# A change to a kernel

A Trainium2 kernel in raw Bass for eight cores. Each change is traced through the code before it is run; then its result is given, and at the end why.

## The inputs

From the reference program:

~~~python
D_MODEL = 1024
BATCH = 4
SEQ = 8192
DEPTH = 2
A_WIDTH = D_MODEL // 2
CONV_WIDTH = 3
B_WIDTH = D_MODEL // 2
POOL_WINDOWS = (2, 4, 8, 16)
B_GROUPS = len(POOL_WINDOWS)
B_GROUP_DIM = B_WIDTH // B_GROUPS
EVEN_IN = 4 * A_WIDTH + 2 * B_WIDTH
EVEN_MIX = A_WIDTH + B_WIDTH
C_WIDTH = D_MODEL
C_HEADS = 8
C_HEAD_DIM = C_WIDTH // C_HEADS
CHUNK = 128
ODD_IN = 3 * C_WIDTH
N_EVEN = (DEPTH + 1) // 2
N_ODD = DEPTH // 2
EPS = 1e-6
def setup_inputs(seed: int = 0) -> dict:
    key = jax.random.key(seed)
    ks = jax.random.split(key, 16)
    f32 = jnp.float32
    nrm = lambda k, shape, s: jax.random.normal(k, shape, f32) * s
    return {
        "x": nrm(ks[0], (BATCH, SEQ, D_MODEL), 1.0),
        "pre_norm": 1.0 + nrm(ks[1], (DEPTH, D_MODEL), 0.05),
        "post_norm": 1.0 + nrm(ks[2], (DEPTH, D_MODEL), 0.05),
        "even_w_in": nrm(ks[3], (N_EVEN, D_MODEL, EVEN_IN), D_MODEL ** -0.5),
        "even_conv_w": nrm(ks[4], (N_EVEN, CONV_WIDTH, A_WIDTH), CONV_WIDTH ** -0.5),
        "even_pool_w": nrm(ks[5], (N_EVEN, B_GROUPS, B_GROUP_DIM, B_GROUP_DIM), B_GROUP_DIM ** -0.5),
        "even_pool_scale": 1.0 + nrm(ks[6], (N_EVEN, B_WIDTH), 0.1),
        "even_w_out": nrm(ks[7], (N_EVEN, EVEN_MIX, D_MODEL), EVEN_MIX ** -0.5),
        "odd_w_in": nrm(ks[8], (N_ODD, D_MODEL, ODD_IN), D_MODEL ** -0.5),
        "odd_ln_g": 1.0 + nrm(ks[9], (N_ODD, C_WIDTH), 0.05),
        "odd_ln_b": nrm(ks[10], (N_ODD, C_WIDTH), 0.02),
        "odd_w_s": nrm(ks[11], (N_ODD, C_HEADS, CHUNK, CHUNK), CHUNK ** -0.5),
        "odd_b_s": 1.0 + nrm(ks[12], (N_ODD, C_HEADS, CHUNK), 0.1),
        "odd_w_out": nrm(ks[13], (N_ODD, C_WIDTH, D_MODEL), C_WIDTH ** -0.5),
    }
~~~

## The kernel

This version passes the check below. Parts that the changes do not touch are left out, as marked.

~~~python
import numpy as np
import concourse.bass as bass
import concourse.mybir as mybir
from concourse.bass_utils import run_bass_kernel_spmd
from contextlib import ExitStack
F32 = mybir.dt.float32
BF16 = mybir.dt.bfloat16
AF = mybir.ActivationFunctionType
ALU = mybir.AluOpType
NCORES = 8
D = 1024
T = 512
NT = 8
NB = 2 * NT
HAL = 16
EPS = 1e-6
RD = 1.0 / 32
NA = 112
NA2 = 384
RING = 6
NPE = 2
def layer_of(k):
    return 0 if k < NT else 1
def _order():
    st = [("ldp", 0, 0), ("ldp", 0, 1), ("ldp", 0, 2), ("ldp", 0, 3), ("ldp", -1, 0),
          ("sq", 0, 0), ("var", 0, 0), ("w0", 0, 0), ("sq", 0, 1), ("var", 0, 1), ("pre", 0, 0), ("sq", 0, 2), ("var", 0, 2),
          ("pre", 0, 1), ("tr", 0, 0), ("w0", 0, 1), ("sq", 0, 3), ("var", 0, 3), ("tr", 0, 1), ("pre", 0, 2),
          ("pre", 0, 3), ("tr", 0, 2), ("tr", 0, 3), ("wx", 0, 0), ("plw", 0, 0), ("w0", 0, 3),
          ("sq", -1, 0), ("var", -1, 0), ("pre", -1, 0), ("w0", 0, 4), ("w0", 0, 2), ("wx", 0, 1), ("w0", 0, 6), ("w0", 0, 7)]
    for k in range(NB):
        p, n = k - 1, k + 1
        last = n == NB
        def nxt(*kinds):
            return [] if last else [(kind, n, i) for kind, i in kinds]
        def prv(*kinds):
            return [] if p < 0 else [(kind, p, i) for kind, i in kinds]
        head = []
        if k >= 2:
            head += [("st", k - 2, 3)]
        head += nxt(("ldp", 2), ("ldp", 3))
        mid1 = prv(("st", 0), ("ldr", 2))
        mid2 = prv(("st", 1), ("ldr", 3))
        mid2 += [("ldr", k, 0), ("ldr", k, 1)]
        if k + 2 < NB:
            mid2 += [("ldp", k + 2, 0), ("ldp", k + 2, 1)]
        mid3 = prv(("st", 2))
        if k == 1:
            head = [("ldr", 0, 0), ("ldr", 0, 1), ("ldp", 2, 0), ("ldp", 2, 1), ("ldp", 2, 2), ("ldp", 2, 3)]
        def out(u):
            return prv(("out", u), ("pvar", u))
        if k == 0:
            st += [("A", 0, 0), ("tr", -1, 0), ("fold", 0, 0), ("ldp", 1, 0), ("ldp", 1, 1), ("w0", 0, 5), ("wx", 0, 2)]
            st += [("A", 0, 1), ("A", -1, 0), ("A", -1, 1), ("conv", 0, 0), ("conv", 0, 1), ("w0", 0, 9), ("w0", 0, 10)]
            st += [("B", -1, 0), ("B", 0, 0), ("ldp", 1, 2), ("ldp", 1, 3), ("fold", 0, 1)]
            st += [("sq", 1, 0), ("var", 1, 0), ("sq", 1, 1), ("var", 1, 1), ("w0", 0, 8), ("wx", 0, 3), ("w0", 0, 11)]
            st += [("A", 0, 2), ("A", -1, 2), ("pre", 1, 0), ("pre", 1, 1), ("conv", 0, 2), ("B", -1, 1), ("B", 0, 1)]
            st += [("fold", 0, 2), ("sq", 1, 2), ("var", 1, 2), ("sq", 1, 3), ("var", 1, 3), ("wout0", 0, 0)]
            st += [("A", 0, 3), ("A", -1, 3), ("pre", 1, 2), ("pre", 1, 3), ("tr", 1, 0), ("tr", 1, 1), ("B", -1, 2), ("fold", 0, 3)]
            st += [("tr", 1, 2), ("tr", 1, 3), ("conv", 0, 3)]
            st += [("B", 0, 2), ("B", -1, 3), ("B", 0, 3)]
        elif layer_of(k) == 0:
            st += head
            st += [("A", k, 0)] + nxt(("sq", 0), ("sq", 1))
            st += [("B", k, 0)] + prv(("out", 0)) + nxt(("ssum", 0), ("var", 0)) + prv(("pvar", 0)) + [("conv", k, 0)]
            st += prv(("pst", 0)) + mid1
            st += [("A", k, 1)] + nxt(("pre", 0), ("pre", 1)) + [("conv", k, 1)]
            st += prv(("out", 1), ("pvar", 1)) + nxt(("sq", 2)) + prv(("pst", 1)) + mid2
            if k == 2:
                st += [("mask", 2, 0)]
            if k == NT - 1:
                st += [("wuz", k, h) for h in range(3)]
            st += [("B", k, 1)] + nxt(("sq", 3), ("tr", 0))
            st += [("A", k, 2)] + nxt(("ssum", 1), ("var", 1), ("tr", 1))
            st += prv(("out", 2), ("pvar", 2)) + [("conv", k, 2)] + [("setup1", 2, 0), ("setup2", 2, 0)] * (k == 2)
            st += prv(("pst", 2)) + mid3 + nxt(("pre", 2), ("pre", 3)) + [("B", k, 2)]
            if k == NT - 1:
                st += [("wuz", k, h) for h in range(3, 6)]
            st += [("A", k, 3)] + nxt(("tr", 2), ("tr", 3), ("gm", 0))
            st += prv(("out", 3), ("pvar", 3)) + [("conv", k, 3)] + prv(("pst", 3)) + [("B", k, 3)]
            if k == 2:
                st += [("wv", 2, 0)]
# ... lines 82 to 120 left out
ORDER = _order()
def _numbered(kinds):
    return {s: n + 1 for n, s in enumerate(s for s in ORDER if s[0] in kinds)}
def build_nc():
    TOK = NT * T
# ... lines 126 to 130 left out
    cst2_d = dt("cst2", [128, NA2], F32, kind="ExternalInput").ap()
    gpo_d = dt("gpo", [128, 2 * D], F32, kind="ExternalInput").ap()
# ... lines 133 to 143 left out
    with es:
        def sb(name, shape, dtype):
            return es.enter_context(nc.sbuf_tensor(name, shape, dtype))
        def ps(name, shape, dtype):
            return es.enter_context(nc.psum_tensor(name, shape, dtype))
        def sem(name):
            return es.enter_context(nc.semaphore(name))
# ... lines 151 to 155 left out
        hT = [sb(f"hT{i}", [128, 8, T], BF16) for i in range(2)]
# ... lines 157 to 167 left out
        tmpv, tmph = tmpa, tmps
        edge = sb("edge", [128, 4 * HAL], F32)
        vbuf = sb("vbuf", [128, 4, D], BF16)
        tmpo = [sb(f"tmpo{i}", [128, D], F32) for i in range(2)]
        gpo = sb("gpo_sb", [128, 2, D], F32)
        cst = sb("cstA", [128, NA], F32)
        cst2 = sb("cst2_sb", [128, NA2], F32)
        onesf = sb("onesf", [128, 128], F32)
        cterm = sb("cterm", [128, 8, 128], F32)
        wsT = sb("wsT_bf", [128, 8, 128], BF16)
        plw = sb("plw_bf", [128, 4, 128], BF16)
        identb = sb("identb", [128, 128], BF16)
        small = sb("small", [128, 354], F32)
        psG = [ps(f"psG{i}", [128, 2 * 512], F32) for i in range(3)]
        psO = ps("psO", [128, D], F32)
        s_cst, s_id, s_wst, s_bsb, s_plw, s_gpo = [
            sem(n) for n in ("cst_in", "ident_in", "wst_in", "bsb_in", "plw_in", "gpo_in")]
        s_ld = [sem(f"ring_in{i}") for i in range(RING)]
        s_st = [sem(f"stored{i}") for i in range(RING)]
        s_w0 = [sem(f"w0_{i}_in") for i in range(12)]
        s_wo = [sem(f"wout{i}_in") for i in range(2)]
        s_wv = sem("wv_in")
        s_wxp = [sem(f"wxp{j}_in") for j in range(4)]
        s_wz = [sem(f"wz{h}_in") for h in range(8)]
        g_eps, s_half, s_warm, s_ones, s_zero, s_rcnt, s_ident, s_masked, s_rows, s_cterm = [
            sem(n) for n in ("pool_eps", "half_done", "warm_done", "ones_done", "zeroed", "rcnt_done", "ident_done", "masked", "rowsums", "cterm_done")]
        p_tr, p_ch, p_ss, p_fold, p_v, p_sv, p_out = [
            sem(n) for n in ("pe_tr", "pe_chunk", "pe_ss", "pe_fold", "pe_v", "pe_sv", "pe_out")]
        a_table, a_sq, a_xs, a_fold, a_xa, a_za, a_xp, a_zp, a_vn, a_zh, a_po = [
            sem(n) for n in ("act_table", "act_sq", "act_xs", "act_fold", "act_xa", "act_za", "act_xp", "act_zp", "act_vn", "act_zh", "act_po")]
        d_var, d_xs, d_hT, d_halo, d_h, d_g, d_c1, d_c2, d_xh, d_sum, d_pool, d_edge, d_yb, d_bn, d_agg, \
            d_lnv, d_nm, d_sv, d_uz, d_pv, d_to, d_pg, d_tr, d_gm = [
                sem(n) for n in ("dve_var", "dve_xs", "dve_hT", "dve_halo", "dve_h", "dve_g", "dve_c1", "dve_c2",
                                 "dve_xh", "dve_sum", "dve_pool", "dve_edge", "dve_yb", "dve_bn", "dve_agg",
                                 "dve_lnv", "dve_nm", "dve_sv", "dve_uz", "dve_pv", "dve_to", "dve_pg", "dve_tr", "dve_gm")]
        g_r, g_c0, g_ya, g_lr, g_yh, g_pr, g_add = [
            sem(n) for n in ("pool_r", "pool_c0", "pool_ya", "pool_lr", "pool_yh", "pool_pr", "pool_add")]
        block = es.enter_context(nc.Block())
        cwc = lambda j, i: cst[:, 16 + j * 3 + i:17 + j * 3 + i]
# ... lines 207 to 233 left out
        nHT = {s: n + (n >= nTr["tr", 0, 3]) for s, n in nTr.items()}
        parts = {"A": ("xa", "gc", "za", "gb"), "B": ("xp", "zp"), "fold": ("f0", "f1"), "V": ("v0", "v1"), "H": ("z", "u"),
                 "S": ("s",), "tr": ("t",), "ssum": ("q",), "setup1": ("r0", "r1")}
# ... lines 237 to 244 left out
        number = {q: n for n, q in enumerate(units)}
        def bank(s, part):
            n = number[s, part] % 6
            return psG[n // 2][:, (n % 2) * 512:(n % 2 + 1) * 512]
# ... lines 249 to 255 left out
        for s in ORDER:
            if s[0] == "st":
                r = use["ldr", s[1], s[2]] % RING
                out_of[r] += 2 if s == ("st", NB - 1, 3) else 1
                stored[s] = (s_st[r], 16 * out_of[r])
        def pso(k, u):
            return psO[:, :] if k < NB - 1 or u == 3 else psG[u][:, :]
        @block.sync
        def _(e):
            def ring_free(s):
                n = use[s] - RING
                if n < 0:
                    return
                kind, k, u = uses[n]
                if kind == "ldp":
                    e.wait_ge(a_xs, nPre["pre", k, u])
                    if k < 1:
                        e.wait_ge(d_xs, nPre["pre", k, u])
                else:
                    e.wait_ge(*stored["st", k, u])
            for s in ORDER:
                kind, k, u = s
                if kind in ("ldp", "ldr"):
                    ti = max(k, 0) % NT
                    rows = HAL if k < 0 else 128
                    src = xh_d if k < 0 else (x_d if layer_of(k) == 0 else x1_d)[ti * T + u * 128:ti * T + u * 128 + 128, :]
                    ring_free(s)
                    if layer_of(k) == 1:
                        e.wait_ge(*stored["st", k - NT, u])
                    if s == ("ldp", 1, 0):
                        e.wait_ge(s_w0[4], 16)
                    if s == ("ldp", 1, 2):
                        e.wait_ge(s_w0[7], 16)
                    if parts_of(s) == 1:
                        e.dma_start(out=row(kind, k, u)[0:rows, :], in_=src).then_inc(loaded(kind, k, u)[0], 16)
                    else:
                        for a in range(4):
                            e.dma_start(out=row(kind, k, u)[32 * a:32 * a + 32, :].rearrange("j (g e) -> j g e", g=4),
                                        in_=src[:, 256 * a:256 * a + 256].rearrange("(g j) e -> j g e", j=32)
                                        ).then_inc(loaded(kind, k, u)[0], 16)
                    if s == ("ldp", 0, 0):
                        e.dma_start(out=cst[:, :], in_=cst_d[:, :]).then_inc(s_cst, 16)
                    if s == ("ldp", 0, 1):
                        e.dma_start(out=cst2[:, :], in_=cst2_d[:, :]).then_inc(s_id, 16)
                    if s == ("ldp", 1, 3):
                        e.wait_ge(s_w0[11], 16)
                        e.dma_start(out=gpo[:, :, :], in_=gpo_d.rearrange("p (l d) -> p l d", l=2)).then_inc(s_gpo, 16)
                    if s == ("ldp", 2, 3):
                        e.dma_start(out=wm, in_=wst_d[:, :]).then_inc(s_wst, 16)
                        e.dma_start(out=cterm[:, :, :], in_=bsb_d.rearrange("p (h t) -> p h t", h=8)).then_inc(s_bsb, 16)
                elif kind == "st":
                    ti = k % NT
                    dst = (x1_d if layer_of(k) == 0 else out_d)[ti * T + u * 128:ti * T + u * 128 + 128, :]
                    if k < NB - 1:
                        e.wait_ge(g_add, nOut["out", k, u])
                    elif u == 3:
                        for eh in range(2):
                            e.wait_ge(d_to, nOut["out", k, u] + eh)
                            e.dma_start(out=dst[:, eh * 512:(eh + 1) * 512],
                                        in_=row("ldr", k, u)[:, eh * 512:(eh + 1) * 512]).then_inc(stored[s][0], 16)
                        continue
                    else:
                        e.wait_ge(d_to, nOut["out", k, u])
# ... lines 319 to 322 left out
        def _(e):
            def bank_free(s, part):
                n = number[s, part] - 6
                if n >= 0:
                    released(*units[n])
            def released(q, part):
                if part == "ha" or part == "gc":
                    e.wait_ge(d_h, nA[q])
# ... lines 331 to 353 left out
                    e.wait_ge(d_sv, nS[q])
                elif part == "t":
                    e.wait_ge(d_hT, nHT[q])
                elif part == "q":
                    e.wait_ge(d_var, nSum1["var", q[1], q[2]])
                elif part == "r0":
                    e.wait_ge(s_cterm, 4)
                elif part == "r1":
                    e.wait_ge(s_cterm, 8)
            def chunk(slot, dst, rhs, ready=None):
                for dk in range(8):
                    if ready is not None:
                        rows_ready(ready, dk)
                    i = e.matmul(out=dst, lhsT=Win[:, slot, dk, :], rhs=rhs[:, dk, :], start=(dk == 0), stop=(dk == 7))
                return i
            def rows_ready(k, dk):
                if k >= NPE:
                    e.wait_ge(d_gm, 8 * (k - NPE) + dk + 1)
                elif dk == 0:
                    e.wait_ge(d_hT, nHT["tr", k, 3] - (k == 0))
                elif dk == 4 and k == 0:
                    e.wait_ge(d_hT, nHT["tr", 0, 3])
            def warm(n):
                for _ in range(n):
                    e.matmul(out=psO[:, 0:512], lhsT=vbuf[:, 0, 0:128], rhs=vbuf[:, 0, 0:512], start=True, stop=True)
            e.wait_ge(s_warm, 1)
            for s in ORDER:
                kind, k, j = s
                if kind == "tr" and k < NPE:
                    if k == 0:
                        warm((14, 4, 4, 4)[j])
                    if k == 0 and j == 0:
                        e.wait_ge(s_ident, 1)
                    rows = HAL if k < 0 else 128
                    xi = xs[(nXs["sq", k, j] - 1) % 4]
                    dst = bank(s, "t").bitcast(BF16)
                    e.wait_ge(a_xs, nPre["pre", k, j])
                    if k < 1:
                        e.wait_ge(d_xs, nPre["pre", k, j])
                    bank_free(s, "t")
                    for dk in range(8):
                        i = e.transpose(out=dst[:, dk * 128:dk * 128 + rows], in_=xi[0:rows, dk * 128:(dk + 1) * 128],
                                        identity=identb[0:rows, 0:rows])
                    i.then_inc(p_tr, 1)
                elif kind in ("A", "B") and k < 0:
                    e.wait_ge(d_hT, nHT["tr", -1, 0])
                    if kind == "A":
                        bank_free(s, "ha")
                        e.wait_ge(s_w0[3 * j], 16)
                        chunk(6 * j, bank(s, "ha")[:, 0:HAL], hTh)
                        chunk(6 * j + 1, bank(s, "ha")[:, HAL:2 * HAL], hTh).then_inc(p_ch, 1)
                    else:
                        bank_free(s, "xp")
                        e.wait_ge(a_fold, 2 * j + 2)
                        chunk(6 * j + 4, bank(s, "xp")[:, 0:HAL], hTh).then_inc(p_ch, 1)
                elif kind in ("A", "B"):
                    if s == ("A", 0, 0):
                        warm(3)
                    for i, part in enumerate(parts[kind]):
                        if k == 0 and i % 2 == 0:
                            e.wait_ge(s_w0[3 * j + (2 if kind == "B" else i // 2)], 16)
                        bank_free(s, part)
                        chunk(6 * j + (4 if kind == "B" else 0) + i, bank(s, part), hT[par(k)],
                              k if s == ("A", k, 0) and i == 0 else None).then_inc(p_ch, 1)
                elif kind == "ssum":
                    e.wait_ge(a_sq, nSq["sq", k, 2 * j + 1])
                    bank_free(s, "q")
                    e.matmul(out=bank(s, "q")[:, 0:8], lhsT=blk, rhs=c_ss(k, 8 * j, 8 * j + 8), start=True,
                             stop=True).then_inc(p_ss, 1)
                elif kind == "fold":
                    e.wait_ge(s_plw, 16)
                    e.wait_ge(s_wxp[j], 16)
                    for dk in range(8):
                        part = f"f{dk // 4}"
                        if dk % 4 == 0:
                            bank_free(s, part)
                        i = e.matmul(out=bank(s, part)[:, dk % 4 * 128:dk % 4 * 128 + 128],
                                     lhsT=wxp[:, j, dk * 128:(dk + 1) * 128], rhs=plw[:, j, :], start=True, stop=True)
                        if dk % 4 == 3:
                            i.then_inc(p_fold, 1)
                elif kind == "V":
                    if nV[s] == 1:
                        e.wait_ge(s_wv, 64)
                    for eh in range(2):
                        part = f"v{eh}"
                        bank_free(s, part)
                        for dk in range(8):
                            if j == 0 and eh == 0:
# ... lines 442 to 445 left out
                elif kind == "H":
                    if k == NT:
                        e.wait_ge(s_wz[j], 16)
                    for i, part in enumerate(("z", "u")):
                        bank_free(s, part)
                        chunk(2 * j + i, bank(s, part), hT[par(k)]).then_inc(p_ch, 1)
                elif kind == "S":
                    bank_free(s, "s")
# ... lines 454 to 465 left out
                elif kind == "out":
# ... lines 467 to 477 left out
                    if k in (0, NT):
                        e.wait_ge(s_wo[l], 64)
                    for eh in range(2):
                        for ck in range(8):
# ... lines 482 to 486 left out
        @block.scalar
        def _(e):
            e.wait_ge(s_zero, 1)
            e.activation(out=small[:, 281:282], in_=small[:, 280:281], func=AF.Square).then_inc(a_table, 1)
            for s in ORDER:
                kind, k, j = s
                if kind == "sq":
                    rows = HAL if k < 0 else 128
                    e.wait_ge(*loaded("ldp", k, j))
                    q = next((q for q in nXs if nXs[q] == nXs[s] - 4), None)
                    if q is not None and q[1] < NPE:
                        e.wait_ge(p_tr, nTr["tr", q[1], q[2]])
                    elif q is not None:
                        e.wait_ge(d_tr, nTr["tr", q[1], q[2]] - 4 * NPE - 1)
                    if k >= NPE:
                        for g in range(4):
# ... lines 503 to 525 left out
                elif kind == "fold":
                    for half in range(2):
                        e.wait_ge(p_fold, 2 * j + 1 + half)
                        e.activation(out=Win[:, 6 * j + 4, 4 * half:4 * half + 4, :].rearrange("p k n -> p (k n)"),
                                     in_=bank(s, f"f{half}"), func=AF.Copy).then_inc(a_fold, 1)
                elif kind == "A" and k < 0:
                    e.wait_ge(p_ch, nCh[s, "ha"])
                    if nA[s] > 2:
                        e.wait_ge(d_h, nA[s] - 2)
                    e.activation(out=tmpa[nA[s] % 2][:, 0:2], in_=bank(s, "ha")[:, HAL - 2:HAL],
                                 func=AF.Copy).then_inc(a_xa, 1)
                elif kind == "A":
                    e.wait_ge(p_ch, nCh[s, "xa"])
                    if nA[s] > 2:
                        e.wait_ge(d_h, nA[s] - 2)
                    e.activation(out=tmpa[nA[s] % 2][:, :], in_=bank(s, "xa"), func=AF.Copy).then_inc(a_xa, 1)
                    e.wait_ge(p_ch, nCh[s, "za"])
                    if realA[s] > 2:
                        e.wait_ge(g_ya, realA[s] - 2)
                    e.activation(out=tmps[realA[s] % 2][:, :], in_=bank(s, "za"), func=AF.Silu).then_inc(a_za, 1)
                elif kind == "B" and k < 0:
                    e.wait_ge(p_ch, nCh[s, "xp"])
                    e.activation(out=xpbuf[j][:, 0:HAL], in_=bank(s, "xp")[:, 0:HAL], func=AF.Copy).then_inc(a_xp, 1)
                elif kind == "B":
                    e.wait_ge(p_ch, nCh[s, "xp"])
                    if k > 0:
                        e.wait_ge(d_xh, realB["B", k - 1, j])
                    e.activation(out=xpbuf[j][:, HAL:HAL + T], in_=bank(s, "xp"), func=AF.Copy).then_inc(a_xp, 1)
                    e.wait_ge(p_ch, nCh[s, "zp"])
                    if realB[s] > 2:
                        e.wait_ge(d_yb, realB[s] - 2)
                    e.activation(out=tmpz[realB[s] % 2][:, :], in_=bank(s, "zp"), func=AF.Silu).then_inc(a_zp, 1)
                elif kind == "vn":
                    e.wait_ge(d_nm, nV["V", k, j])
# ... lines 560 to 565 left out
                elif kind == "H":
                    e.wait_ge(p_ch, nCh[s, "z"])
                    if nH[s] > 2:
                        e.wait_ge(g_yh, nH[s] - 2)
                    else:
                        e.wait_ge(g_ya, len(realA))
                    e.activation(out=tmph[nH[s] % 2][:, :], in_=bank(s, "z"), func=AF.Silu).then_inc(a_zh, 1)
                elif kind == "out":
                    e.wait_ge(p_out, nOut[s])
# ... lines 575 to 590 left out
        def _(e):
            nSum = 0
            e.wait_ge(s_cst, 16)
            e.wait_ge(s_zero, 1)
            e.reciprocal(out=small[:, 282:346], in_=cst[:, 48:112]).then_inc(s_rcnt, 1)
            for s in ORDER:
                kind, k, j = s
                l = layer_of(k)
                if kind == "var" and k >= NPE:
                    lo, hi = vcols(k, j)
                    e.wait_ge(p_ss, 2 * (k - NPE) + j + 1)
                    e.tensor_scalar(out=c_var(k, lo, hi), in0=bank(("ssum", k, j), "q")[:, 0:8], scalar1=EPS,
                                    scalar2=None, op0=ALU.add).then_inc(d_var, 1)
                elif kind == "pre" and k < 1:
                    rows = HAL if k < 0 else 128
                    xi = xs[(nXs["sq", k, j] - 1) % 4]
                    e.wait_ge(g_r, nVar[var_of(k, j)])
                    e.tensor_scalar(out=xi.rearrange("p (c a i) -> p a c i", c=8, a=4)[0:rows, 2:4],
                                    in0=row("ldp", k, j).rearrange("p (a c i) -> p a c i", a=4, c=8)[0:rows, 2:4],
                                    scalar1=c_r(k, j, j + 1)[0:rows, :], scalar2=None, op0=ALU.mult).then_inc(d_xs, 1)
                    if s == ("pre", 0, 0):
                        e.wait_ge(s_id, 16)
                        e.tensor_copy(out=identb[:, :], in_=identf).then_inc(s_ident, 1)
                elif kind == "tr" and k >= NPE:
                    e.wait_ge(a_xs, nPre["pre", k, j])
                    if k >= 2 and j == 0:
                        e.wait_ge(p_ch, last_chunk[k - 2])
                    e.transpose(out=hT[par(k)][:, :, j * 128:(j + 1) * 128],
                                in_=xs[(nXs["sq", k, j] - 1) % 4].rearrange("p (c t) -> p c t", c=8)).then_inc(d_tr, 1)
                elif kind == "gm":
                    e.wait_ge(d_tr, 4 * (k - NPE + 1))
                    for c in range(8):
                        e.tensor_scalar(out=hT[par(k)][:, c, :], in0=hT[par(k)][:, c, :],
                                        scalar1=cst[:, l * 8 + c:l * 8 + c + 1], scalar2=None,
                                        op0=ALU.mult).then_inc(d_gm, 1)
                elif kind == "tr":
# ... lines 627 to 630 left out
                    if s == ("tr", 0, 3):
                        for c in (0, 4):
                            e.tensor_tensor(out=dst[:, c:c + 4, :],
                                            in0=src.rearrange("p (k t) -> p k t", k=8)[:, c:c + 4, 0:rows],
                                            in1=cst[:, l * 8 + c:l * 8 + c + 4].unsqueeze(2).to_broadcast([128, 4, rows]),
                                            op=ALU.mult).then_inc(d_hT, 1)
                        continue
                    e.tensor_tensor(out=dst, in0=src.rearrange("p (k t) -> p k t", k=8)[:, :, 0:rows],
                                    in1=cst[:, l * 8:(l + 1) * 8].unsqueeze(2).to_broadcast([128, 8, rows]),
                                    op=ALU.mult).then_inc(d_hT, 1)
                elif kind == "A" and k < 0:
                    e.wait_ge(a_xa, nA[s])
                    e.tensor_tensor(out=hbuf[j][:, 0:2], in0=bank(s, "ha")[:, 2 * HAL - 2:2 * HAL],
                                    in1=tmpa[nA[s] % 2][:, 0:2], op=ALU.mult).then_inc(d_h, 1)
                elif kind == "A":
                    b = realA[s] % 2
                    e.wait_ge(a_xa, nA[s])
                    e.wait_ge(p_ch, nCh[s, "gc"])
                    if k > 0:
                        e.wait_ge(g_c0, realA["A", k - 1, j])
# ... lines 651 to 654 left out
                    e.wait_ge(a_za, realA[s])
                    e.wait_ge(p_ch, nCh[s, "gb"])
                    e.tensor_tensor(out=tmps[b][:, :], in0=bank(s, "gb"), in1=tmps[b][:, :],
                                    op=ALU.mult).then_inc(d_g, 1)
# ... lines 659 to 707 left out
                elif kind == "V":
                    for eh in range(2):
                        e.wait_ge(p_v, 2 * nV[s] - 1 + eh)
                        e.bn_stats(out=c_ln(k, j, eh * 6, eh * 6 + 6), in_=bank(s, f"v{eh}")).then_inc(d_bn, 1)
                    e.wait_ge(d_bn, 2 * nV[s])
                    e.bn_aggr(out=c_ln(k, j, 12, 14), in_=c_ln(k, j, 0, 12)).then_inc(d_agg, 1)
# ... lines 714 to 720 left out
                elif kind == "H":
                    b = nH[s] % 2
                    e.wait_ge(p_ch, nCh[s, "u"])
                    e.wait_ge(a_zh, nH[s])
                    e.tensor_tensor(out=tmph[b][:, :], in0=bank(s, "u"), in1=tmph[b][:, :],
                                    op=ALU.mult).then_inc(d_uz, 1)
                elif kind == "S":
                    b = nS[s] % 2
                    e.wait_ge(p_sv, nS[s])
                    if nS[s] == 1:
                        e.wait_ge(s_cterm, 8)
                    if nS[s] > 2:
                        e.wait_ge(g_yh, nS[s] - 2)
                    e.scalar_tensor_tensor(out=tmpv[b][:, :].rearrange("p (c t) -> p c t", c=4),
                                           in0=bank(s, "s").rearrange("p (c t) -> p c t", c=4), scalar=lngc(j),
                                           in1=cterm[:, j, :].unsqueeze(1).to_broadcast([128, 4, 128]), op0=ALU.mult,
                                           op1=ALU.add).then_inc(d_sv, 1)
                elif kind == "mask":
                    wmh = wm.rearrange("p (h t) -> p h t", h=8)
                    e.wait_ge(s_wst, 16)
                    e.tensor_tensor(out=wmh, in0=wmh, in1=maskv.unsqueeze(1).to_broadcast([128, 8, 128]),
                                    op=ALU.mult).then_inc(s_masked, 1)
                    e.wait_ge(s_masked, 1)
                    e.tensor_copy(out=wsT[:, :, :], in_=wmh).then_inc(s_masked, 1)
                elif kind == "setup2":
                    e.wait_ge(s_bsb, 16)
                    for h in range(8):
                        e.wait_ge(s_rows, 1 + h // 4)
                        rs = bank(("setup1", 2, 0), f"r{h // 4}")
                        e.scalar_tensor_tensor(out=cterm[:, h, :], in0=rs[:, (h % 4) * 128:(h % 4 + 1) * 128],
                                               scalar=lnbc(h), in1=cterm[:, h, :], op0=ALU.mult,
                                               op1=ALU.add).then_inc(s_cterm, 1)
                elif kind == "pvar" and k == NB - 1 and j == 3:
                    n = nOut["out", k, j]
                    tmp = tmpo[n % 2]
# ... lines 756 to 778 left out
                elif kind == "pg":
# ... lines 780 to 783 left out
                    else:
                        e.wait_ge(d_to, n - 2)
                    e.tensor_tensor(out=tmpo[n % 2][:, :], in0=pso(k, j), in1=gpo[:, l, :],
                                    op=ALU.mult).then_inc(d_pg, 1)
                elif kind == "pst" and k == NB - 1:
                    n = nOut["out", k, j]
                    x_in = row("ldr", k, j)
                    e.wait_ge(*loaded("ldr", k, j))
                    e.wait_ge(d_pg, j + 1)
                    e.wait_ge(g_pr, n)
                    e.scalar_tensor_tensor(out=x_in[:, :], in0=tmpo[n % 2][:, :], scalar=c_pr(k, j), in1=x_in[:, :],
                                           op0=ALU.mult, op1=ALU.add).then_inc(d_to, 1)
                elif kind == "pst":
                    n = nOut["out", k, j]
                    e.wait_ge(g_pr, n)
                    if n == 1:
                        e.wait_ge(s_gpo, 16)
                    e.scalar_tensor_tensor(out=tmpo[n % 2][:, :], in0=pso(k, j), scalar=c_pr(k, j), in1=gpo[:, l, :],
                                           op0=ALU.mult, op1=ALU.mult).then_inc(d_to, 1)
        @block.gpsimd
        def _(e):
            e.memset(ap=small[:, 0:282], constant=0.0).then_inc(s_zero, 1)
            e.memset(ap=neghalf(8), constant=-0.5).then_inc(s_half, 1)
            e.memset(ap=vbuf[:, 0, 0:512], constant=0.0).then_inc(s_warm, 1)
            e.wait_ge(s_half, 1)
            for s in ORDER:
                kind, k, j = s
                if kind == "w0":
                    n = j // 3 * 5 + 2 * (j % 3)
                    if j == 0:
                        e.wait_ge(*loaded("ldp", 0, 1))
                    if j % 3 == 2:
                        e.dma_start(out=Win[:, 2 * j + 1, :, :], in_=win0_d[n, :, :, :]).then_inc(s_w0[j], 16)
                    else:
                        e.dma_start(out=Win[:, 2 * j:2 * j + 2, :, :], in_=win0_d[n:n + 2, :, :, :].rearrange(
                            "s p k n -> p s k n")).then_inc(s_w0[j], 16)
                elif kind == "wx":
                    e.dma_start(out=wxp[:, j, :], in_=wxp_d[j, :, :]).then_inc(s_wxp[j], 16)
                elif kind == "plw":
                    e.dma_start(out=plw[:, :, :], in_=plw_d[:, :, :]).then_inc(s_plw, 16)
                    e.memset(ap=onesf[:, :], constant=1.0).then_inc(s_ones, 1)
                elif kind == "var":
                    lo, hi = vcols(k, j)
                    if k < NPE:
                        e.wait_ge(a_sq, nSq["sq", k, hi - 1])
                        e.tensor_scalar(out=c_var(k, lo, hi), in0=c_ss(k, lo, hi), scalar1=EPS, scalar2=0.0,
                                        op0=ALU.add, op1=ALU.add).then_inc(g_eps, 1)
                        e.wait_ge(g_eps, nVar[s])
                    else:
                        e.wait_ge(d_var, nSum1["var", k, j])
                    e.tensor_tensor(out=c_r(k, lo, hi), in0=c_var(k, lo, hi), in1=neghalf(hi - lo),
                                    op=ALU.pow).then_inc(g_r, 1)
# ... lines 836 to 870 left out
                elif kind == "wout0":
                    for q in range(4):
                        e.dma_start(out=Wout0[:, 2 * q:2 * q + 2, :],
                                    in_=wout_d[0][q * 256:(q + 1) * 256, :].rearrange(
                                        "(k p) n -> p k n", p=128)).then_inc(s_wo[0], 16)
                elif kind == "wv":
                    e.wait_ge(s_masked, 2)
# ... lines 878 to 883 left out
                elif kind == "wuz":
                    q = ("A", k, j // 3) if j % 3 < 2 else ("B", k, j // 3)
                    e.wait_ge(p_ch, nCh[q, parts[q[0]][(2 * j + 1) % 6 % 4]])
                    e.dma_start(out=Win[:, 2 * j:2 * j + 2, :, :], in_=winz_d[2 * j:2 * j + 2, :, :, :].rearrange(
                        "s p k n -> p s k n")).then_inc(s_wz[j], 16)
                elif kind == "wout1":
                    e.wait_ge(p_ch, nCh[("B", NT - 1, 3), "zp"])
                    e.dma_start(out=Wout[1][:, 2 * j:2 * j + 2, :],
                                in_=wout_d[1][j * 256:(j + 1) * 256, :].rearrange(
                                    "(k p) n -> p k n", p=128)).then_inc(s_wo[1], 16)
    return nc
def _host_consts(core, pre_norm, post_norm, conv_w, pool_scale, ln_g, ln_b):
    c = np.zeros((128, NA), np.float32)
    for l in range(2):
# ... lines 898 to 906 left out
    return c
def _host_consts2():
    c = np.zeros((128, NA2), np.float32)
    c[:, 0:128] = np.eye(128, dtype=np.float32)
    s = np.arange(128)
    c[:, 128:256] = (s[:, None] <= s[None, :]).astype(np.float32)
    c[:, 256:384] = (s[:, None] % 32 == s[None, :] % 32).astype(np.float32)
    return c
def _chunks(w, order):
    c = w.reshape(8, 128, w.shape[1] // 128, 128).transpose(2, 1, 0, 3)
    return np.ascontiguousarray(c[order])
PLACES = np.arange(D).reshape(4, 8, 32).transpose(1, 0, 2).reshape(D)
_NC_CACHE = {}
def kernel(**inputs):
# ... lines 921 to 925 left out
    TOK = NT * T
    gpo = np.ascontiguousarray(np.broadcast_to(a["post_norm"].reshape(1, 2 * D), (128, 2 * D)))
    w0, w1 = a["even_w_in"][0][PLACES], a["odd_w_in"][0][PLACES]
# ... lines 929 to 956 left out
~~~

## The check

Each version is built for the chip and then run in the instruction-level simulator with its race detector on. The run must end, and the outputs must be finite and agree with the reference within bounds. A version can fail by a data race, a semaphore race, a deadlock, NaN or inf, wrong values, a read of memory that it has not written, or a refusal by the build. The simulator fills memory that was never written with NaN and refuses most reads of bytes that still belong to an earlier tile.

## Change 1, to the kernel above

~~~diff
--- before.py
+++ after.py
@@ -26,7 +26,8 @@
           ("sq", 0, 0), ("var", 0, 0), ("w0", 0, 0), ("sq", 0, 1), ("var", 0, 1), ("pre", 0, 0), ("sq", 0, 2), ("var", 0, 2),
           ("pre", 0, 1), ("tr", 0, 0), ("w0", 0, 1), ("sq", 0, 3), ("var", 0, 3), ("tr", 0, 1), ("pre", 0, 2),
           ("pre", 0, 3), ("tr", 0, 2), ("tr", 0, 3), ("wx", 0, 0), ("plw", 0, 0), ("w0", 0, 3),
-          ("sq", -1, 0), ("var", -1, 0), ("pre", -1, 0), ("w0", 0, 4), ("w0", 0, 2), ("wx", 0, 1), ("w0", 0, 6), ("w0", 0, 7)]
+          ("sq", -1, 0), ("var", -1, 0), ("pre", -1, 0), ("w0", 0, 4), ("w0", 0, 2), ("wx", 0, 1), ("w0", 0, 6), ("w0", 0, 7),
+          ("w0", 0, 5), ("wx", 0, 2), ("w0", 0, 9), ("w0", 0, 10), ("w0", 0, 8), ("wx", 0, 3), ("w0", 0, 11)]
     for k in range(NB):
         p, n = k - 1, k + 1
         last = n == NB
@@ -49,15 +50,24 @@
         def out(u):
             return prv(("out", u), ("pvar", u))
         if k == 0:
-            st += [("A", 0, 0), ("tr", -1, 0), ("fold", 0, 0), ("ldp", 1, 0), ("ldp", 1, 1), ("w0", 0, 5), ("wx", 0, 2)]
-            st += [("A", 0, 1), ("A", -1, 0), ("A", -1, 1), ("conv", 0, 0), ("conv", 0, 1), ("w0", 0, 9), ("w0", 0, 10)]
+            st += [("A", 0, 0), ("tr", -1, 0), ("fold", 0, 0), ("ldp", 1, 0), ("ldp", 1, 1)]
+            st += [("A", 0, 1), ("A", -1, 0), ("A", -1, 1), ("conv", 0, 0), ("conv", 0, 1)]
             st += [("B", -1, 0), ("B", 0, 0), ("ldp", 1, 2), ("ldp", 1, 3), ("fold", 0, 1)]
-            st += [("sq", 1, 0), ("var", 1, 0), ("sq", 1, 1), ("var", 1, 1), ("w0", 0, 8), ("wx", 0, 3), ("w0", 0, 11)]
+            st += [("sq", 1, 0), ("var", 1, 0), ("sq", 1, 1), ("var", 1, 1), ("wout0", 0, 0)]
             st += [("A", 0, 2), ("A", -1, 2), ("pre", 1, 0), ("pre", 1, 1), ("conv", 0, 2), ("B", -1, 1), ("B", 0, 1)]
-            st += [("fold", 0, 2), ("sq", 1, 2), ("var", 1, 2), ("sq", 1, 3), ("var", 1, 3), ("wout0", 0, 0)]
+            st += [("fold", 0, 2), ("sq", 1, 2), ("var", 1, 2), ("sq", 1, 3), ("var", 1, 3)]
             st += [("A", 0, 3), ("A", -1, 3), ("pre", 1, 2), ("pre", 1, 3), ("tr", 1, 0), ("tr", 1, 1), ("B", -1, 2), ("fold", 0, 3)]
             st += [("tr", 1, 2), ("tr", 1, 3), ("conv", 0, 3)]
             st += [("B", 0, 2), ("B", -1, 3), ("B", 0, 3)]
+        elif k == 1:
+            st += head
+            st += [("A", k, 0), ("B", k, 0), ("out", p, 0), ("pvar", p, 0), ("conv", k, 0), ("pst", p, 0)] + mid1
+            st += [("A", k, 1)] + nxt(("sq", 0), ("sq", 1)) + [("conv", k, 1), ("out", p, 1), ("pvar", p, 1)]
+            st += [("pst", p, 1)] + mid2 + [("B", k, 1)] + nxt(("ssum", 0), ("var", 0), ("sq", 2))
+            st += [("A", k, 2)] + nxt(("pre", 0), ("pre", 1), ("sq", 3)) + [("out", p, 2), ("pvar", p, 2), ("conv", k, 2)]
+            st += [("pst", p, 2)] + mid3 + nxt(("tr", 0), ("ssum", 1), ("var", 1)) + [("B", k, 2)]
+            st += nxt(("tr", 1)) + [("A", k, 3)] + nxt(("pre", 2), ("pre", 3), ("tr", 2), ("tr", 3), ("gm", 0))
+            st += [("out", p, 3), ("pvar", p, 3), ("conv", k, 3), ("pst", p, 3), ("B", k, 3)]
         elif layer_of(k) == 0:
             st += head
             st += [("A", k, 0)] + nxt(("sq", 0), ("sq", 1))
@@ -180,8 +190,9 @@
         small = sb("small", [128, 354], F32)
         psG = [ps(f"psG{i}", [128, 2 * 512], F32) for i in range(3)]
         psO = ps("psO", [128, D], F32)
-        s_cst, s_id, s_wst, s_bsb, s_plw, s_gpo = [
-            sem(n) for n in ("cst_in", "ident_in", "wst_in", "bsb_in", "plw_in", "gpo_in")]
+        s_cst, s_id, s_blk, s_wst, s_bsb, s_plw = [
+            sem(n) for n in ("cst_in", "ident_in", "blk_in", "wst_in", "bsb_in", "plw_in")]
+        s_gpo = [sem(f"gpo{l}_in") for l in range(2)]
         s_ld = [sem(f"ring_in{i}") for i in range(RING)]
         s_st = [sem(f"stored{i}") for i in range(RING)]
         s_w0 = [sem(f"w0_{i}_in") for i in range(12)]
@@ -283,9 +294,9 @@
                     if layer_of(k) == 1:
                         e.wait_ge(*stored["st", k - NT, u])
                     if s == ("ldp", 1, 0):
-                        e.wait_ge(s_w0[4], 16)
+                        e.wait_ge(s_w0[7], 16)
                     if s == ("ldp", 1, 2):
-                        e.wait_ge(s_w0[7], 16)
+                        e.wait_ge(s_w0[9], 16)
                     if parts_of(s) == 1:
                         e.dma_start(out=row(kind, k, u)[0:rows, :], in_=src).then_inc(loaded(kind, k, u)[0], 16)
                     else:
@@ -293,13 +304,15 @@
                             e.dma_start(out=row(kind, k, u)[32 * a:32 * a + 32, :].rearrange("j (g e) -> j g e", g=4),
                                         in_=src[:, 256 * a:256 * a + 256].rearrange("(g j) e -> j g e", j=32)
                                         ).then_inc(loaded(kind, k, u)[0], 16)
-                    if s == ("ldp", 0, 0):
+                    if s == ("ldp", 0, 1):
                         e.dma_start(out=cst[:, :], in_=cst_d[:, :]).then_inc(s_cst, 16)
-                    if s == ("ldp", 0, 1):
-                        e.dma_start(out=cst2[:, :], in_=cst2_d[:, :]).then_inc(s_id, 16)
+                        e.dma_start(out=cst2[:, 0:128], in_=cst2_d[:, 0:128]).then_inc(s_id, 16)
                     if s == ("ldp", 1, 3):
-                        e.wait_ge(s_w0[11], 16)
-                        e.dma_start(out=gpo[:, :, :], in_=gpo_d.rearrange("p (l d) -> p l d", l=2)).then_inc(s_gpo, 16)
+                        e.dma_start(out=cst2[:, 128:384], in_=cst2_d[:, 128:384]).then_inc(s_blk, 16)
+                        e.wait_ge(s_wo[0], 32)
+                        e.dma_start(out=gpo[:, 0, :], in_=gpo_d[:, 0:D]).then_inc(s_gpo[0], 16)
+                    if s == ("ldp", 3, 3):
+                        e.dma_start(out=gpo[:, 1, :], in_=gpo_d[:, D:2 * D]).then_inc(s_gpo[1], 16)
                     if s == ("ldp", 2, 3):
                         e.dma_start(out=wm, in_=wst_d[:, :]).then_inc(s_wst, 16)
                         e.dma_start(out=cterm[:, :, :], in_=bsb_d.rearrange("p (h t) -> p h t", h=8)).then_inc(s_bsb, 16)
@@ -366,6 +379,13 @@
                         rows_ready(ready, dk)
                     i = e.matmul(out=dst, lhsT=Win[:, slot, dk, :], rhs=rhs[:, dk, :], start=(dk == 0), stop=(dk == 7))
                 return i
+            def first_half(pair):
+                e.wait_ge(d_hT, nHT["tr", 0, 1])
+                e.wait_ge(s_w0[pair], 16)
+                for i in (2 * pair, 2 * pair + 1):
+                    part = parts["A"][i]
+                    bank_free(("A", 0, 0), part)
+                    chunk(i, bank(("A", 0, 0), part)[:, 0:256], hT[0][:, :, 0:256])
             def rows_ready(k, dk):
                 if k >= NPE:
                     e.wait_ge(d_gm, 8 * (k - NPE) + dk + 1)
@@ -381,7 +401,9 @@
                 kind, k, j = s
                 if kind == "tr" and k < NPE:
                     if k == 0:
-                        warm((14, 4, 4, 4)[j])
+                        warm((14, 4, 4, 0)[j])
+                    if k == 0 and j == 3:
+                        first_half(0)
                     if k == 0 and j == 0:
                         e.wait_ge(s_ident, 1)
                     rows = HAL if k < 0 else 128
@@ -395,6 +417,8 @@
                         i = e.transpose(out=dst[:, dk * 128:dk * 128 + rows], in_=xi[0:rows, dk * 128:(dk + 1) * 128],
                                         identity=identb[0:rows, 0:rows])
                     i.then_inc(p_tr, 1)
+                    if k == 0 and j == 3:
+                        first_half(1)
                 elif kind in ("A", "B") and k < 0:
                     e.wait_ge(d_hT, nHT["tr", -1, 0])
                     if kind == "A":
@@ -408,7 +432,10 @@
                         chunk(6 * j + 4, bank(s, "xp")[:, 0:HAL], hTh).then_inc(p_ch, 1)
                 elif kind in ("A", "B"):
                     if s == ("A", 0, 0):
-                        warm(3)
+                        for i, part in enumerate(parts["A"]):
+                            chunk(i, bank(s, part)[:, 256:512], hT[0][:, :, 256:512],
+                                  0 if i == 0 else None).then_inc(p_ch, 1)
+                        continue
                     for i, part in enumerate(parts[kind]):
                         if k == 0 and i % 2 == 0:
                             e.wait_ge(s_w0[3 * j + (2 if kind == "B" else i // 2)], 16)
@@ -416,6 +443,8 @@
                         chunk(6 * j + (4 if kind == "B" else 0) + i, bank(s, part), hT[par(k)],
                               k if s == ("A", k, 0) and i == 0 else None).then_inc(p_ch, 1)
                 elif kind == "ssum":
+                    if k == NPE and j == 0:
+                        e.wait_ge(s_blk, 16)
                     e.wait_ge(a_sq, nSq["sq", k, 2 * j + 1])
                     bank_free(s, "q")
                     e.matmul(out=bank(s, "q")[:, 0:8], lhsT=blk, rhs=c_ss(k, 8 * j, 8 * j + 8), start=True,
@@ -737,6 +766,7 @@
                                            op1=ALU.add).then_inc(d_sv, 1)
                 elif kind == "mask":
                     wmh = wm.rearrange("p (h t) -> p h t", h=8)
+                    e.wait_ge(s_blk, 16)
                     e.wait_ge(s_wst, 16)
                     e.tensor_tensor(out=wmh, in0=wmh, in1=maskv.unsqueeze(1).to_broadcast([128, 8, 128]),
                                     op=ALU.mult).then_inc(s_masked, 1)
@@ -796,8 +826,8 @@
                 elif kind == "pst":
                     n = nOut["out", k, j]
                     e.wait_ge(g_pr, n)
-                    if n == 1:
-                        e.wait_ge(s_gpo, 16)
+                    if j == 0 and k in (0, NT):
+                        e.wait_ge(s_gpo[l], 16)
                     e.scalar_tensor_tensor(out=tmpo[n % 2][:, :], in0=pso(k, j), scalar=c_pr(k, j), in1=gpo[:, l, :],
                                            op0=ALU.mult, op1=ALU.mult).then_inc(d_to, 1)
         @block.gpsimd
~~~

### Trace

1. The diff, hunk by hunk.
 - Preamble: seven weight DMAs (w0 5, 9, 10, 8, 11 and wx 2, 3) move up on the Pool queue.
 - k == 0: those entries go, and `("wout0", 0, 0)` moves ahead of A(0,2).
 - k == 1: a new branch with another interleave of sq, ssum, var, pre and tr of block 2.
 - Semaphores: s_blk is added and s_gpo becomes a list of two.
 - Sync: ldp(1,0) and ldp(1,2) wait on s_w0[7] and s_w0[9]. cst moves. cst2 is split at column 128, gpo by layer. A new `e.wait_ge(s_wo[0], 32)` appears.
 - PE: first_half splits the columns of A(0,0) at 256, some warm matmuls go, and ssum waits on s_blk.
 - DVE: mask waits on s_blk, pst on s_gpo[l].

2. Early weights: can they overwrite or block anything? The w0 DMAs fill Win slots that nothing has used before (w0[5] fills slot 11; w0[9] fills 18 and 19). Their own branch has no wait except `if j == 0: e.wait_ge(*loaded("ldp", 0, 1))`, and ldp(0,1) precedes them on sync; the var entries ahead of them on Pool wait for work on loads that also precede ldp(1,0). Each has its own semaphore. s_w0[7] and s_w0[9] are therefore reached without sync passing ldp(1,0), so these two sync waits form no cycle. The allocations of wxp and Wout0 are in left-out lines; no verdict rests on them.

3. Does first_half use banks still in use? Before A(0,0) the printed order has tr(0,0) to tr(0,3), which gives numbers 0 to 3. Then xa = 4, gc = 5, za = 6, gb = 7, on banks 4, 5, 0, 1. The unit list itself is in left-out lines, but `n = number[s, part] - 6` fits this. xa and gc need no release. za waits for tr(0,0) and gb for tr(0,1) through d_hT, both already produced at d_hT >= 2. tr(0,3) writes bank 3 between the halves. No bank is shared with a live reader.

4. Are the operands ready? `e.wait_ge(d_hT, nHT["tr", 0, 1])` is 2, and DVE has by then written hT[0] columns 0 to 255. `e.wait_ge(s_w0[pair], 16)` covers slots 0,1 and then 2,3, as `Win[:, 2 * j:2 * j + 2]` loads them. The second half passes ready = 0 for part 0. `ready is not None` holds, so dk 0 waits for d_hT >= 4 and dk 4 for 5: all of tr(0,3).

5. Does the second `start=True` harm columns 0 to 255? The Trainium skill's PSUM page says that first_mm clears bits over the whole bank but not data. The first half is complete by then, since PE matmuls run in program order, so its data stays and nothing more accumulates onto it. Four p_ch increments follow the second halves, matching nCh, so ACT and DVE read only after both halves. The removed warm matmuls carried no semaphore.

6. Can first_half stall for ever? Its first call precedes tr(0,3) on PE, its second follows; both need DVE's tr(0,1), which follows PE's second transpose. DVE's pre(0,2) and pre(0,3) need only variances and loads. No cycle appears.

7. The cst2 split. identity columns 0:128 arrive under s_id, awaited by `identb`. Mask and block matrix columns arrive under s_blk. The first ssum in ORDER is ssum(2,0), and `if k == NPE and j == 0` matches it; later ssums follow on PE. The mask waits too. The DMA at ldp(1,3) precedes the gpo wait, so it is not held back.

8. gpo halves. Layer 0 is first read at pst(0,0), where k in (0, NT) and j == 0, so s_gpo[0] is awaited. Layer 1 is loaded after ldp(3,3) and first awaited at pst(NT,0). pg of NB-1 comes later on DVE. Closed.

9. k == 1 order. sq(2,0) takes number 10 and waits for tr(1,0), done in block 0. ssum(2,0) waits for sq(2,1), which is earlier. ssum(2,1) waits for sq(2,3); ACT reaches that after pre(2,1), which needs var(2,0), also earlier. tr(2,0) waits for last_chunk[0], then gm for d_tr 4. On sync, ldp(3,0) is use 19 and needs pre(2,2); ldp(3,1) needs pre(2,3). Both precede st(0,2), but neither pre needs that store: they follow A(1,3) and var(2,1). ldr(0,3) is issued before them. No cycle.

10. The new throttle: what meets `e.wait_ge(s_wo[0], 32)`? The increments come from
 `for q in range(4): ... .then_inc(s_wo[0], 16)`.
 Four DMAs are issued back to back on the Pool queue with no wait between them, all on one semaphore, totalling 64. A count of 32 can be met by q0 and q1, by q2 and q3, by any other pair, or by partial counts of all four. The DMA page of the Trainium skill says that each of the 16 engines posts its own +1, that completion is not FIFO per issuing engine, and that an intermediate value does not tell which bytes landed. Single-queue issue order therefore fixes nothing.

11. Is any value damaged by that? The gpo transfer reads only gpo_d and writes a region unrelated to Wout0; PE still uses `e.wait_ge(s_wo[l], 64)` before matmuls. The data is safe, but the wait itself is satisfied by different sets of increments. The replaced wait was `s_w0[11], 16`, a single DMA's full count. The printed waits on two other shared counts, s_wv at 64 and s_wo at 64 before the matmuls, use full totals. This one is a true partial count, and it matches what a semaphore-race check names.

12. Could 32 be unreachable, which would hang first? wout0 follows var(1,1), whose loads ldp(1,0) and ldp(1,1) were issued before on sync. conv(0,0) and conv(0,1) use work of block 0. The wait is reached.

13. Weighing: the PSUM split, the cst2 and gpo splits and the reorder all close on printed lines. The one open fault is the wait for 32 out of four unordered 16-increments; it is met on sync early in block 0, on every schedule, whatever the data. What remains uncertain is whether the detector counts DMAs of one Pool queue as ordered. The forecast is a semaphore race at the gpo load.

Verdict before the run: it fails with a semaphore race (chance of passing: 23 in 100).

### Result

The version failed with a semaphore race.

~~~text
SemaphoreRace: SP (I-66) waits for semaphore $132 wout0_in >= 32, which can be met by Pool (I-10186) (incremented it to 16), Pool (I-10187) (incremented it to 32) and also by Pool (I-10188) (incremented it to 48), Pool (I-10189) (incremented it to 64): on hardware the wait may pass after either.
~~~

## Trying a fix

Steps 10 and 11 found it: SP (I-66) waits for `wout0_in` >= 32 among Pool's four unordered increments, I-10186 to I-10189. Only the total, 64, names a fixed set; waiting for it keeps the gpo load behind Wout0 without a new semaphore or a Pool wait.

~~~diff
--- before.py
+++ after.py
@@ -310,5 +310,5 @@
                     if s == ("ldp", 1, 3):
                         e.dma_start(out=cst2[:, 128:384], in_=cst2_d[:, 128:384]).then_inc(s_blk, 16)
-                        e.wait_ge(s_wo[0], 32)
+                        e.wait_ge(s_wo[0], 64)
                         e.dma_start(out=gpo[:, 0, :], in_=gpo_d[:, 0:D]).then_inc(s_gpo[0], 16)
                     if s == ("ldp", 3, 3):
~~~

At 64 all four increments are needed, so no other subset can meet the wait. The four DMAs are issued without waits between them, so 64 is reachable wherever 32 was. Sync is held longer, but `wout0` depends only on loads issued before the gpo wait, so no cycle appears. The remaining risk is a second fault hidden by this one, in the new block 1 order or in an overlap that rests on left-out allocations. Chance of passing: 88 in 100.

The patched version passed the check.

The run confirms that the wait for 64 passes the whole check; the patched version was not run on a chip. It cures the fault, but gives up the start of the gpo load at half of Wout0. The forecast's "`wout0` depends only on loads issued before the gpo wait" is false: Pool first passes var(1,1), with `e.wait_ge(a_sq, nSq["sq", k, hi - 1])`, which needs ScalarE's work. No cycle follows from that.

## Why change 1 failed

Among DMA increments of one semaphore, one that a wait did not count is safe only if ordered after the wait or after the counted increments. Here the two increments that are not counted are ordered after neither: nothing waits between the four DMAs, their packets may be spread over the DMA engines, and nothing is ordered across engines. Before the change, sync waited on `s_w0[11], 16`, one DMA's full count.

By the code an early pass on a chip would harm no data; only the start of the gpo load would vary.

The trace in hindsight. The forecast was right, and step 10 decided it. Step 11 rightly kept the race apart from any data fault, and step 12 rightly held that the wait is reached. The result settles the doubt of step 13 for this wait: the detector does not count the increments of these four DMAs of one Pool queue as ordered.

Steps 3 and 9 rested partly on left-out numbering (the unit list, `nXs`, `last_chunk`), and step 12 passed over Pool's left-out lines for conv. The trace named no second fault, and the patched version, which differs from the failing one in that wait alone, showed none.

To carry over. When a change adds a wait on a semaphore that several DMAs share, add up all increments that can be outstanding: a value below that total, such as 32 of 64, can be met by different DMAs, unless the increments that are not counted are ordered after the wait or after the counted ones. Issue on one queue does not give that order, and it makes no difference that the wait only throttles a transfer.
